# A change to a kernel

A Trainium2 kernel in Tile. Each change is traced through the code before it is run; then its result is given, and at the end why.

## The inputs

From the reference program:

~~~python
D_MODEL = 1024
BATCH = 1
SEQ = 1024
DEPTH = 1
DEC_BATCH = 1
DEC_SEQ = 32
PAST_LEN = 512
CHUNK = 64
Q_BLOCK = 128
H_A = 8
NOPE = 64
ROPE = 32
DV = 64
Q_RANK = 384
KV_RANK = 256
ROPE_BASE = 10000.0
H_B = 8
D_HB = 64
D_FF = 2816
CONV_W = 3
EPS = 1e-6
NEG = -1e30
MLA_SCALE = (NOPE + ROPE) ** -0.5
SB_SCALE = D_HB ** -0.5
IN_SPLITS = [int(v) for v in np.cumsum([Q_RANK, KV_RANK, ROPE, H_B * D_HB, H_B * D_HB, H_B * D_HB, D_MODEL])]
N_IN = Q_RANK + KV_RANK + ROPE + 3 * H_B * D_HB + 2 * D_MODEL
kernel_name = "mla_stickbreaking_gated_hybrid_streaming_step"
_drawn_inputs = setup_inputs
def setup_inputs(seed: int = 0) -> dict:
    key = jax.random.key(seed)
    ks = iter(jax.random.split(key, 40))
    nrm = lambda shape, s=1.0: jax.random.normal(next(ks), shape, jnp.float32) * s
    gain = lambda n: 1.0 + nrm((DEPTH, n), 0.05)
    L = DEPTH
    return {
        "x_prompt": nrm((BATCH, SEQ, D_MODEL)),
        "x_sample": nrm((DEC_BATCH, DEC_SEQ, D_MODEL)),
        "cache_mla_ckv": nrm((L, DEC_BATCH, PAST_LEN, KV_RANK)),
        "cache_mla_krope": nrm((L, DEC_BATCH, PAST_LEN, ROPE)),
        "cache_sb_k": nrm((L, DEC_BATCH, PAST_LEN, H_B, D_HB)),
        "cache_sb_v": nrm((L, DEC_BATCH, PAST_LEN, H_B, D_HB)),
        "state_ffn_conv": nrm((L, DEC_BATCH, CONV_W - 1, 2 * D_FF)),
        "c_prompt": nrm((BATCH, D_MODEL)),
        "c_sample": nrm((DEC_BATCH, D_MODEL)),
        "w_ada": nrm((L, D_MODEL, 6 * D_MODEL), D_MODEL ** -0.5),
        "b_ada": nrm((L, 6 * D_MODEL), 0.01),
        "g_pre_mix": gain(D_MODEL),
        "g_post_mix": gain(D_MODEL),
        "g_pre_ffn": gain(D_MODEL),
        "g_post_ffn": gain(D_MODEL),
        "w_in": nrm((L, D_MODEL, N_IN), D_MODEL ** -0.5),
        "g_q_lat": gain(Q_RANK),
        "w_uq": nrm((L, Q_RANK, H_A * (NOPE + ROPE)), Q_RANK ** -0.5),
        "g_kv_lat": gain(KV_RANK),
        "w_uk": nrm((L, KV_RANK, H_A * NOPE), KV_RANK ** -0.5),
        "w_uv": nrm((L, KV_RANK, H_A * DV), KV_RANK ** -0.5),
        "w_proj_a": nrm((L, H_A * DV, D_MODEL), (H_A * DV) ** -0.5),
        "w_proj_b": nrm((L, H_B * D_HB, D_MODEL), (H_B * D_HB) ** -0.5),
        "w_out": nrm((L, D_MODEL, D_MODEL), D_MODEL ** -0.5),
        "w_up": nrm((L, D_MODEL, 2 * D_FF), D_MODEL ** -0.5),
        "conv_w": nrm((L, CONV_W, 2 * D_FF), CONV_W ** -0.5),
        "conv_b": nrm((L, 2 * D_FF), 0.01),
        "w_down": nrm((L, D_FF, D_MODEL), D_FF ** -0.5),
    }
def setup_inputs(seed=0):
    import zlib
    import numpy as np
    out = dict(_drawn_inputs(seed))
    spreads = {}
    factors = {'cache_mla_krope': 2.693, 'b_ada': 3.413, 'g_q_lat': 8.0, 'conv_b': 8.0}
    for name, (base, spread) in spreads.items():
        noise = np.random.default_rng([zlib.crc32(name.encode()), seed]).standard_normal(out[name].shape)
        drawn = base * np.exp(spread * noise) if base else spread * noise
        out[name] = __import__('jax').numpy.asarray(drawn.astype(out[name].dtype))
    for name, factor in factors.items():
        out[name] = (out[name] * factor).astype(out[name].dtype)
    return out
~~~

## The kernel

This version passes the check below. Parts that the changes do not touch are left out, as marked.

~~~python
import numpy as np
from contextlib import ExitStack
import concourse.bass as bass
import concourse.tile as tile
from concourse import mybir
F32 = mybir.dt.float32
F32R = mybir.dt.float32r
BF16 = mybir.dt.bfloat16
AF = mybir.ActivationFunctionType
ALU = mybir.AluOpType
AX = mybir.AxisListType
PSUM = bass.MemoryType.PSUM
DRAM = bass.MemoryType.DRAM
P = 128
D = 1024
KT = 8
TP = 1024
TS = 32
T = TP + TS
NB = 352
PAST = 512
KS = PAST + TS
# ... lines 23 to 28 left out
BIG = 1056
class K:
    def __init__(self, tc, a, ctx):
        self.tc, self.nc, self.a, self.ctx = tc, tc.nc, a, ctx
        self.n = 0
# ... lines 34 to 40 stand in the diff
        return self.tl(self.ps, [P, 512], F32, tag)
    def hi(self, out, in_, scale=1.0):
        self.nc.scalar.activation(out, in_, AF.Identity, scale=scale)
    def lo(self, out, full, hi):
        self.nc.vector.tensor_tensor(out, full, hi.bitcast(F32), ALU.subtract)
    def mm3(self, ps, lh, ll, rh, rl, start, stop):
        m = self.nc.tensor.matmul
        m(ps, lh, rh, start=start, stop=False)
        m(ps, lh, rl, start=False, stop=False)
        m(ps, ll, rh, start=False, stop=stop)
    def wload(self, parts):
        nc = self.nc
        raw = self.tl(self.W, [P, 1024], F32, "wr")
        for c0, n, src, k in parts:
            nc.sync.dma_start(raw[:, c0 : c0 + n].rearrange("p (k c) -> p k c", k=k), src)
        return raw
    def wsplit(self, raw, n=1024):
        h = self.tl(self.W, [P, 1024], F32R, "wh")
        l = self.tl(self.W, [P, 1024], F32R, "wl")
        self.hi(h[:, :n], raw[:, :n])
        self.lo(l[:, :n], raw[:, :n], h[:, :n])
        return h, l
# ... lines 63 to 69 left out
    def sumsq(self, src, rows, pool, tag, width=1024):
# ... lines 71 to 74 left out
    def consts(self):
# ... lines 76 to 79 left out
        self.ps = self.ctx.enter_context(self.tc.tile_pool(name="ps", bufs=2, space=PSUM))
        self.dr = self.ctx.enter_context(self.tc.tile_pool(name="scratch", bufs=1, space=DRAM))
        self.W = self.ctx.enter_context(self.tc.tile_pool(name="w", bufs=2))
        def ct(shape, dt=F32, name="c"):
# ... lines 84 to 97 left out
        self.mq = ct([1, P], BF16)
        nc.vector.memset(self.mq[:, 0:64], 1.0)
        nc.vector.memset(self.mq[:, 64:128], 0.0)
        self.mk64 = ct([1, 64], BF16)
# ... lines 102 to 116 left out
        ps = self.bank("tr")
# ... lines 118 to 125 left out
        ps = self.bank("tr")
# ... lines 127 to 129 left out
    def ada_prep(self, tp):
# ... lines 131 to 134 left out
        sg = self.tl(tp, [16, P], F32, "sg")
        nc.scalar.activation(sg, cr, AF.Exp, scale=-1.0)
        nc.vector.tensor_scalar(sg, sg, 1.0, None, ALU.add)
        nc.vector.reciprocal(sg, sg)
        nc.vector.tensor_tensor(sg, sg, cr, ALU.mult)
        ps = self.bank("tr")
        nc.tensor.transpose(ps[:, :16], sg, self.idt[:16, :16])
        self.cT = self.cp.tile([P, 8, 32], F32, name="cT")
        nc.vector.memset(self.cT, 0.0)
        nc.vector.tensor_copy(self.cT[:, :, 0:2], ps[:, 0:16].rearrange("p (j k) -> p k j", j=2))
        self.gtd = self.dr.tile([2, 2, D], F32, name="gtd")
# ... lines 146 to 163 stand in the diff
            tr = self.bank("tr")
            for c in range(2):
                nc.tensor.transpose(tr[:, c * P : c * P + P], self.acc[:, c * P : c * P + P], self.idt)
            nc.vector.tensor_copy(
                self.adaT[:, v].rearrange("p (j c) e -> p c j e", j=4),
                tr[:, 0:256].rearrange("p (c j r) -> p c j r", c=2, j=4)[:, :, :, 0:2],
            )
            if v in (1, 4):
                self.gain(self.g1 if v == 1 else self.g2, v, 0 if v == 1 else 8)
            if v in (2, 5):
                for j in range(4):
                    nc.gpsimd.dma_start(self.gtd[v // 3, :, j * 256 : j * 256 + 256], self.acc[32 * j : 32 * j + 2])
        del self.ada_todo[:n]
# ... lines 177 to 217 left out
        ps = self.bank("tr")
# ... lines 219 to 222 left out
    def new_H(self):
        self.Hp = self.tc.alloc_tile_pool(name=self.nm("H"), bufs=1, side="right")
        self.Hh = [self.Hp.tile([P, T], F32R, name=self.nm("hh")) for _ in range(KT)]
        self.Hl = [self.Hp.tile([P, T], F32R, name=self.nm("hl")) for _ in range(KT)]
    def stage_h(self):
# ... lines 228 to 230 left out
        with self.tc.tile_pool(name="st_h", bufs=2) as tp, self.tc.tile_pool(name="wada", bufs=8) as wp:
# ... lines 232 to 249 left out
    def mtile(self, wh, wl, xh, xl, blocks, nk, tag="mm"):
        for c0, n in blocks:
# ... lines 252 to 256 left out
    BLK = ((0, NB), (NB, NB), (2 * NB, NB))
    def w_in_tile(self, c0):
        raw = self.wload([(0, 1024, self.a["w_in"][0, :, c0 : c0 + P].rearrange("(k p) c -> p k c", p=P), 8)])
        h, l = self.wsplit(raw)
        v = lambda t: t.rearrange("p (k c) -> p k c", k=8)
        return v(h), v(l)
    def to_natural(self, f, outs, ev):
        nc = self.nc
        for t0 in (0, 4, 8):
            tr = self.bank("tr")
            n = 4 if t0 < 8 else 1
            for j in range(n):
# ... lines 269 to 275 stand in the diff
        Qo = self.tl(self.Sp, [P, TP], F32R, "Q")
        wh, wl = self.w_in_tile(q0)
        for c0, n, ps in self.mtile(wh, wl, self.Hh, self.Hl, self.BLK, KT):
            m = min(n, TP - c0)
            c = slice(c0, c0 + m)
            self.hi(Qe[0:64, c], ps[0:64, :m], 0.125)
            self.hi(Qo[64:128, c], ps[64:128, :m], 0.125)
            st = nc.vector.scalar_tensor_tensor
            st(Qe[64:128, c], ps[0:64, :m], 0.125, Qe[0:64, c].bitcast(F32), ALU.mult, ALU.subtract)
            st(Qo[0:64, c], ps[64:128, :m], 0.125, Qo[64:128, c].bitcast(F32), ALU.mult, ALU.subtract)
            if m < n:
                nc.scalar.mul(self.qsb[:, p], ps[:, m:n], 0.125)
        KHe = self.tl(self.Sp, [P, TP], F32R, "KH")
        KHo = self.tl(self.Sp, [P, TP], F32R, "KH")
        KL = self.tl(self.Sp, [P, TP], F32R, "KL")
        kf = self.tl(self.At, [P, BIG], F32, "big")
        wh, wl = self.w_in_tile(k0)
        for c0, n, ps in self.mtile(wh, wl, self.Hh, self.Hl, self.BLK, KT):
            nc.scalar.copy(kf[:, c0 : c0 + n], ps[:, :n])
        s = slice(0, TP)
        nc.vector.tensor_copy(KHe[0:64, s], kf[0:64, s])
        nc.vector.tensor_copy(KHo[64:128, s], kf[64:128, s])
        self.lo(KL[0:64, s], kf[0:64, s], KHe[0:64, s])
        self.lo(KL[64:128, s], kf[64:128, s], KHo[64:128, s])
        self.hi(KHe[64:128, s], kf[0:64, s])
        self.hi(KHo[0:64, s], kf[64:128, s])
# ... lines 302 to 308 stand in the diff
                    dst = a[f"sb{name}_p"][0, 0, t0 * P : (t0 + n) * P, pc].rearrange("(j r) h d -> r j (h d)", r=P)
                else:
                    dst = a[f"sb{name}_s"][0, 0, :, pc].rearrange("r h d -> r (h d)").unsqueeze(1)
                nc.gpsimd.dma_start(dst, st[:r, : n * P].rearrange("r (j c) -> r j c", j=n))
                if after:
                    after(st, tr, t0, n, r)
            return ev
        self.to_natural(kf, None, ev_out("k"))
        V = self.tl(self.Sp, [P, 8, 2, P], F32R, "V")
        vf = self.tl(self.At, [P, BIG], F32, "big")
        wh, wl = self.w_in_tile(v0)
        for c0, n, ps in self.mtile(wh, wl, self.Hh, self.Hl, self.BLK, KT):
            nc.scalar.copy(vf[:, c0 : c0 + n], ps[:, :n])
        def vsplit(st, tr, t0, n, r):
            if t0 < 8:
                sv = st.rearrange("r (j h d) -> r j h d", j=4, h=2)
                nc.vector.tensor_copy(V[:, t0 : t0 + 4, :, 0:64], sv)
# ... lines 326 to 334 stand in the diff
            rows = slice(64 * h, 64 * h + 64)
            nc.tensor.matmul(ps[:, :n], Q[:, q], KH[:, c0 : c0 + n], start=True, stop=False)
            if last:
                d = i * P - c0
# ... lines 339 to 363 stand in the diff
        np_ = len(pieces)
        mx = self.tl(self.sm, [P, 2], F32, "mx")
        for i, (ps, c0, n) in enumerate(pieces):
            nc.vector.tensor_reduce(mx[:, i : i + 1], ps[:, :n], AX.X, ALU.max, negate=True)
# ... lines 368 to 373 left out
        for i, (ps, c0, n) in enumerate(pieces):
            nc.scalar.activation(B[:, c0 : c0 + n], ps[:, :n], AF.Exp, bias=m, accum_out=sm[:, i : i + 1])
        s = sm[:, 0:1]
        rc = self.tl(self.sm, [P, 1], F32, "rc")
        if np_ == 2:
            nc.vector.tensor_tensor(rc, sm[:, 0:1], sm[:, 1:2], ALU.add)
            s = rc
        ri = self.tl(self.sm, [P, 1], F32, "ri")
# ... lines 382 to 388 stand in the diff
            for i in (2 * u, 2 * u + 1):
                w = (i + 1) * P
                np_ = 1 if w <= 512 else 2
                n = w // np_
                pieces = []
                for j in range(np_):
                    ps = self.tl(self.ps, [P, 512], F32, "s")
                    score(h, ps, i, j * n, max(n, 256), j == np_ - 1)
                    pieces.append((ps, j * n, n))
                at.append(weights(pieces, w))
            pv = self.tl(self.ps, [P, 512], F32, "pv")
            for jb in range(0, 2 * u + 2, 2):
                diag = jb == 2 * u
                tr = self.bank("tr")
                c0 = P if diag else 0
                for s in range(2):
                    b = jb + 1 - s
                    for q in range(2):
                        if b <= 2 * u + q:
                            nc.tensor.transpose(tr[:, (2 * s + q) * P : (2 * s + q + 1) * P],
                                                at[q][:, b * P : b * P + P], self.idt)
                if diag:
                    ph, pl = self.PTd[self.ptd_i % len(self.PTd)]
                    self.ptd_i += 1
                else:
                    ph = self.tl(self.At, [P, 512], F32R, "PTh")
                    pl = self.tl(self.At, [P, 512], F32R, "PTl")
                self.hi(ph[:, c0:], tr[:, c0:])
                self.lo(pl[:, c0:], tr[:, c0:], ph[:, c0:])
# ... lines 418 to 429 stand in the diff
        tr = self.bank("tr")
        for j in range(4):
            nc.tensor.transpose(tr[:, j * P : j * P + P], B[:, j * P : j * P + P], self.idt)
        nc.scalar.copy(PT[:, 0:512], tr)
        tr = self.bank("tr")
        nc.tensor.transpose(tr[:TS, :P], B[:, 512:544], self.idt)
        nc.scalar.copy(PT[:TS, 512:640], tr[:TS, :P])
        return PT
    def pv_sample(self, PT, b, vals, os):
        nc = self.nc
        for pp in range(2):
            pv = self.tl(self.ps, [P, 512], F32, "pv")
            for kt in range(5):
                r = P if kt < 4 else TS
                nc.tensor.matmul(pv[:, :64], vals(kt, pp), PT[:r, kt * P + pp * 64 : kt * P + pp * 64 + 64],
                                 start=kt == 0, stop=kt == 4)
            for h in range(2):
                nc.vector.tensor_copy(os[64 * h : 64 * h + 64, 2 * b + pp, :],
# ... lines 448 to 455 stand in the diff
            nc.vector.tensor_copy(QZ[r, :, 32 * h : 32 * h + 32], self.qsb[r])
        for b in range(2):
            hs = slice(4 * b, 4 * b + 4)
            ck = self.tl(self.At, [P, TP], F32, "A")
# ... lines 460 to 465 stand in the diff
            for pp in range(2):
                tr = self.bank("tr")
                for t in range(4):
                    c = t * 256 + pp * P
                    nc.tensor.transpose(tr[:, t * P : t * P + P], ck[:, c : c + P], self.idt)
                nc.scalar.copy(KT_[pp][:, :PAST], tr)
                nc.vector.tensor_copy(KT_[pp][:, PAST:KS], self.ksb[:, 2 * b + pp])
            pieces = []
            for j in range(2):
                ps = self.tl(self.ps, [P, 512], F32, "s")
                for pp in range(2):
                    c = j * 272
                    r = slice(64 * pp, 64 * pp + 64)
                    nc.tensor.matmul(ps[r, :272], QZ[:, 2 * b + pp], KT_[pp][:, c : c + 272], start=True, stop=j == 0)
                    if j == 1:
                        nc.tensor.matmul(ps[r, :272], self.idb[:, r], self.msk[:, P : P + 272],
                                         start=False, stop=True)
                pieces.append((ps, j * 272, 272))
            B = self.sb_weights(pieces, KS)
            PT = self.ptrans_sample(B)
# ... lines 486 to 492 stand in the diff
        nc = self.nc
# ... lines 494 to 509 stand in the diff
            l = self.At.tile([P, 512], F32R, name=self.nm("ptd"), bufs=1)
            for x in (h, l):
# ... lines 512 to 545 stand in the diff
            nc.vector.tensor_tensor(u, r, r, ALU.mult)
            nc.vector.tensor_tensor(u, u, v, ALU.mult)
            nc.vector.tensor_scalar(u, u, -0.5, 1.5, ALU.mult, ALU.add)
            nc.vector.tensor_tensor(r, r, u, ALU.mult)
            for k, x in enumerate(f):
                y = x[:, c0 : c0 + w]
# ... lines 552 to 571 stand in the diff
                    nc.vector.tensor_copy(x[:, c0 : c0 + n_], ps[:, :n_])
            return f
# ... lines 574 to 580 stand in the diff
                    for k in range(2):
                        x = fc[k][:, (t + j) * P : (t + j) * P + r]
                        nc.tensor.transpose(tr[:r, j * 256 + k * P : j * 256 + k * P + P], x, self.idt)
                nc.scalar.copy(st[:r, : n * 256], tr[:r, : n * 256])
                if t < 8:
                    nc.gpsimd.dma_start(a["ckv_p"][0, 0, t * P : (t + 2) * P].rearrange("(j r) c -> r j c", r=P),
                                        st.rearrange("r (j c) -> r j c", j=2))
                else:
                    nc.gpsimd.dma_start(a["ckv_s"][0, 0], st[:r, :256])
            for k in range(2):
                self.hi(self.CPh[k], fc[k][:, :TP])
                self.lo(self.CPl[k], fc[k][:, :TP], self.CPh[k])
                nc.vector.tensor_copy(self.CN[:, k * TS : k * TS + TS], fc[k][:, TP:T])
# ... lines 594 to 596 left out
        raw = self.wload([(0, 256, a["w_in"][0, :, 640:672].rearrange("(k p) c -> p k c", p=P), 8)])
        h = self.tl(self.W, [P, 1024], F32R, "wh")
        l = self.tl(self.W, [P, 1024], F32R, "wl")
        rv = raw[:, 0:256].rearrange("p (k c) -> p k c", k=8)
        hv, lv = (x.rearrange("p (k c) -> p k c", k=8) for x in (h, l))
        for c in range(2):
# ... lines 603 to 625 stand in the diff
                            st[:, 0:256].rearrange("r (t c) -> r t c", t=8))
        nc.gpsimd.dma_start(a["krope_s"][0, 0], st[:TS, 256:288])
        fq = latent(0, 3)
        self.lat_norm(fq, 16, 384)
# ... lines 630 to 636 stand in the diff
                              a["cache_mla_krope"][0, 0].rearrange("(t p) c -> p t c", p=P))
# ... lines 638 to 676 stand in the diff
            ])
            h = self.tl(self.W, [P, 1024], F32R, "wh")
            l = self.tl(self.W, [P, 1024], F32R, "wl")
            rq = raw[:, 0:576].rearrange("p (k h c) -> p k h c", k=3, h=2)
            hq, lq = (x[:, 0:768].rearrange("p (k h c) -> p k h c", k=3, h=2) for x in (h, l))
            for d0, s0, n in ((0, 0, 96), (96, 80, 16), (112, 64, 16)):
                for e in range(2):
                    self.hi(hq[:, :, e, d0 : d0 + n], rq[:, :, e, s0 : s0 + n])
                    self.lo(lq[:, :, e, d0 : d0 + n], rq[:, :, e, s0 : s0 + n], hq[:, :, e, d0 : d0 + n])
# ... lines 686 to 727 stand in the diff
        KSm = M.tile([P, 4, KS], F32, name="KSm")
        VSm = [M.tile([P, 5, 256], F32, name=f"VSm{i}") for i in range(2)]
        CSh = self.CSh = [M.tile([P, KS], F32R, name=self.nm("CSh")) for _ in range(2)]
        CSl = self.CSl = [M.tile([P, KS], F32R, name=self.nm("CSl")) for _ in range(2)]
        cc = self.tl(self.At, [P, TP], F32, "A")
        nc.sync.dma_start(cc.rearrange("p (t c) -> p t c", t=4),
                          a["cache_mla_ckv"][0, 0].rearrange("(t p) c -> p t c", p=P))
        for k in range(2):
            tr = self.bank("tr")
            for t in range(4):
                nc.tensor.transpose(tr[:, t * P : t * P + P], cc[:, t * 256 + k * P : t * 256 + k * P + P], self.idt)
            self.hi(CSh[k][:, :PAST], tr)
# ... lines 740 to 743 left out
        raw = self.wload([(0, 1024, a["w_uk"][0].rearrange("(k p) c -> p k c", p=P), 2)])
        hk, lk = (x.rearrange("p (k c) -> p k c", k=2) for x in self.wsplit(raw))
        for p in range(4):
            pc = slice(p * P, p * P + P)
            for c0, n, ps in self.mtile(hk[:, :, pc], lk[:, :, pc], CSh, CSl, ((0, 272), (272, 272)), 2):
                nc.scalar.copy(KSm[:, p, c0 : c0 + n], ps[:, :n])
        raw = self.wload([(0, 1024, a["w_uv"][0].rearrange("(k p) c -> p k c", p=P), 2)])
        hv, lv = (x.rearrange("p (k c) -> p k c", k=2) for x in self.wsplit(raw))
        for t in range(5):
            r = P if t < 4 else TS
            tk = slice(t * P, t * P + r)
            ps = self.bank("mm")
            for k in range(2):
# ... lines 757 to 770 stand in the diff
                pieces.append((ps, j * 272, 272))
            PT = self.ptrans_sample(self.mla_weights(pieces, KS))
            def vals(kt, pp):
                r = P if kt < 4 else TS
                return VSm[b][:r, kt, pp * P : pp * P + P]
            self.pv_sample(PT, b, vals, os)
        nc.gpsimd.dma_start(self.oad[:, :, TP:T].rearrange("k p t -> p k t"), os)
        M.release()
    def natural(self, facc, lhs, ws, first, done=None):
        nc = self.nc
        n = 0
        for t in range(8):
            tk = slice(t * P, t * P + P)
# ... lines 784 to 795 left out
    def natural_s(self, facc, lhs, ws, first, done=None):
        nc = self.nc
        ps = self.bank("pv")
        mm = [(x, w) for x, wl in zip(lhs, ws) for w in wl]
# ... lines 800 to 831 left out
    def stage_merge(self):
# ... lines 833 to 835 left out
        E3 = self.tc.alloc_tile_pool(name="mrg3", bufs=2)
        O = self.tc.alloc_tile_pool(name="mrgo", bufs=1, side="right")
        OT = {}
        for nm, d in (("b", self.obd), ("a", self.oad)):
# ... lines 840 to 848 left out
        def nat(done=None):
# ... lines 850 to 857 left out
        for m in range(KT):
            mc = slice(m * P, (m + 1) * P)
            raw = self.wload([(0, 512, a["w_proj_a"][0, :, mc].rearrange("(k p) c -> p k c", p=P), 4),
# ... lines 861 to 883 left out
            raw = self.tl(self.W, [P, D], F32, "wr")
# ... lines 885 to 891 left out
        tmp = self.tl(E3, [P, T], F32, "t")[:, :D]
# ... lines 893 to 918 left out
    def stage_ffn(self):
# ... lines 920 to 922 left out
        F = self.tc.alloc_tile_pool(name="ffn", bufs=2)
        UW = 1060
        YW = 1058
        pend = []
        def up(ch):
            ys = []
            for s in range(2):
                cc = s * NCH + ch
                raw = self.wload([(0, 1024, a["w_up"][0, :, cc * P : cc * P + P].rearrange("(k p) c -> p k c", p=P),
# ... lines 932 to 953 left out
            gh = self.tl(F, [P, TP], F32R, "gh")
            gl = self.tl(F, [P, TP], F32R, "gl")
# ... lines 956 to 959 left out
            raw = self.tl(F, [P, D], F32, "dr")
# ... lines 961 to 973 left out
        tr = self.bank("tr")
        st = self.tl(F, [P, UW], F32, "ue")[:44, :512]
# ... lines 976 to 982 left out
        tmp = self.tl(self.W, [P, D], F32, "wr")
        Gs, tmps, xs = (self.tl(F, [P, 256], F32, g) for g in ("Gs", "tmps", "xs"))
        self.gate_rows(1, "g_post_ffn", G, Gs, tmp, tmps)
        def done(t):
# ... lines 987 to 992 left out
            x = self.tl(F, [P, UW], F32, "ue")[:, :D]
            nc.sync.dma_start(x, self.x1d[t])
            self.post(f, self.rstd(self.sumsq(f, P, F, "y", YW), D, P), G, x)
            nc.gpsimd.dma_start(a["y_p"][0, t * P : t * P + P], f)
        down(N - 1, done)
        F.release()
        F1.release()
        self.Hp.release()
# ... lines 1001 to 1010 stand in the diff
    with ExitStack() as ctx:
        K(tc, a, ctx).run()
_INS = ["x_prompt", "x_sample", "cache_mla_ckv", "cache_mla_krope", "cache_sb_k", "cache_sb_v", "state_ffn_conv",
        "c_prompt", "c_sample", "w_ada", "b_ada", "g_pre_mix", "g_post_mix", "g_pre_ffn", "g_post_ffn", "w_in",
        "g_q_lat", "w_uq", "g_kv_lat", "w_uk", "w_uv", "w_proj_a", "w_proj_b", "w_out", "w_up", "conv_w", "conv_b",
        "w_down"]
_OUTS = [("y_p", (1, TP, D)), ("y_s", (1, TS, D)),
         ("ckv_p", (1, 1, TP, 256)), ("krope_p", (1, 1, TP, 32)), ("sbk_p", (1, 1, TP, 8, 64)),
         ("sbv_p", (1, 1, TP, 8, 64)), ("conv_p", (1, 1, 2, 2 * FF)),
         ("ckv_s", (1, 1, TS, 256)), ("krope_s", (1, 1, TS, 32)), ("sbk_s", (1, 1, TS, 8, 64)),
         ("sbv_s", (1, 1, TS, 8, 64)), ("conv_s", (1, 1, 2, 2 * FF))]
# ... lines 1022 to 1047 left out
    for i, (n, shape) in enumerate(_OUTS):
# ... lines 1049 to 1053 left out
~~~

## The check

Each version is built for the chip and then run in the instruction-level simulator with its race detector on. The run must end, and the outputs must be finite and agree with the reference within bounds. A version can fail by a data race, a semaphore race, a deadlock, NaN or inf, wrong values, a read of memory that it has not written, or a refusal by the build. The simulator fills memory that was never written with NaN and refuses most reads of bytes that still belong to an earlier tile. Tile gives a tile its slot at its first write; tiles of one tag take their slots in the order in which the code first writes them, while other ready work may be reordered; a deadlock over slots is found when the kernel is built.

## Change 1, to the kernel above

~~~diff
--- before.py
+++ after.py
@@ -34,7 +34,7 @@
     def nm(self, s):
         self.n += 1
         return f"{s}_{self.n}"
-    BUFS = {"A": 6, "Q": 3, "big": 3, "t": 6, "gh": 3, "gl": 3, "ada": 1}
+    BUFS = {"A": 5, "QX": 3, "nl": 5, "f": 3, "t": 6, "gh": 3, "gl": 3, "ada": 1}
     def tl(self, pool, shape, dt=F32, tag=None):
         return pool.tile(shape, dt, tag=tag, name=self.nm(tag or "t"), bufs=self.BUFS.get(tag))
     def bank(self, tag):
@@ -146,18 +146,20 @@
         self.ada_todo = [(v, k) for v in range(6) for k in range(KT)]
     def ada_step(self, n, pool, tp):
         nc, a = self.nc, self.a
-        for v, k in self.ada_todo[:n]:
-            if k == 0:
-                self.acc = self.tl(tp, [P, 256], F32, "ada")
+        for i in range(0, n, 2):
+            ps = self.bank("mm")
+            for v, k in self.ada_todo[i : i + 2]:
+                if k == 0:
+                    self.acc = self.tl(tp, [P, 256], F32, "ada")
+                    for j in range(4):
+                        c = v * D + j * 256
+                        nc.sync.dma_start(self.acc[32 * j : 32 * j + 32],
+                                          a["b_ada"][0, c : c + 256].partition_broadcast(32))
+                w = self.tl(pool, [P, D], F32, "wr")
+                nc.sync.dma_start(w, a["w_ada"][0, k * P : (k + 1) * P, v * D : (v + 1) * D])
                 for j in range(4):
-                    c = v * D + j * 256
-                    nc.sync.dma_start(self.acc[32 * j : 32 * j + 32], a["b_ada"][0, c : c + 256].partition_broadcast(32))
-            w = self.tl(pool, [P, D], F32, "wr")
-            nc.sync.dma_start(w, a["w_ada"][0, k * P : (k + 1) * P, v * D : (v + 1) * D])
-            ps = self.bank("mm")
-            for j in range(4):
-                nc.tensor.matmul(ps[32 * j : 32 * j + 32, :256], self.cT[:, k], w[:, j * 256 : j * 256 + 256],
-                                 start=True, stop=True)
+                    nc.tensor.matmul(ps[32 * j : 32 * j + 32, :256], self.cT[:, k], w[:, j * 256 : j * 256 + 256],
+                                     start=k % 2 == 0, stop=k % 2 == 1)
             nc.vector.tensor_tensor(self.acc, self.acc, ps[:, :256], ALU.add)
             if k < KT - 1:
                 continue
@@ -269,7 +271,7 @@
                 r = P if t0 < 8 else TS
                 nc.tensor.transpose(tr[:r, j * P : j * P + P], f[:, (t0 + j) * P : (t0 + j) * P + r], self.idt)
             ev(tr, t0, n, P if t0 < 8 else TS)
-    def sb_pair(self, p):
+    def sb_project(self, p):
         nc, a = self.nc, self.a
         q0, k0, v0 = 672 + p * P, 672 + 512 + p * P, 672 + 1024 + p * P
         Qe = self.tl(self.Sp, [P, TP], F32R, "Q")
@@ -302,7 +304,7 @@
         nc.gpsimd.tensor_copy(self.ksb[:, p], kf[:, TP:T])
         def ev_out(name, after=None):
             def ev(tr, t0, n, r):
-                st = self.tl(self.Sp, [P, 512], F32, "nat")
+                st = self.tl(self.X, [P, 512], F32, "nat")
                 nc.scalar.copy(st[:r, : n * P], tr[:r, : n * P])
                 pc = slice(2 * p, 2 * p + 2)
                 if t0 < 8:
@@ -326,9 +328,11 @@
                 nc.vector.tensor_tensor(V[:, t0 : t0 + 4, :, 64:128], sv,
                                         V[:, t0 : t0 + 4, :, 0:64].bitcast(F32), ALU.subtract)
             else:
-                nc.gpsimd.tensor_copy(self.vsb[:, p * P : p * P + P], st[:r, :P])
+                nc.gpsimd.dma_start(self.vsbd[:, p * P : p * P + P], st[:r, :P])
         self.to_natural(vf, None, ev_out("v", vsplit))
-        o = self.tl(self.At, [P, BIG], F32, "big")
+        return Qe, Qo, KHe, KHo, KL, V
+    def sb_attend(self, p, Qe, Qo, KHe, KHo, KL, V):
+        nc = self.nc
         def score(h, ps, i, c0, n, last):
             q = slice(i * P, (i + 1) * P)
             Q, KH = (Qe, KHe) if h == 0 else (Qo, KHo)
@@ -339,25 +343,23 @@
                 nc.tensor.matmul(ps[:, d : d + P], self.idb, self.msk[:, 0:P], start=False, stop=False)
             nc.tensor.matmul(ps[:, :n], Q[rows, q], KL[rows, c0 : c0 + n], start=False, stop=True)
         for h in range(2):
-            self.attend(h, score, self.sb_weights, V, o)
-        nc.gpsimd.dma_start(self.obd[p, :, 0:TP], o[:, 0:TP])
+            self.attend(h, score, self.sb_weights, lambda b: V[:, b, h], self.obd[p])
     def sb_weights(self, pieces, w):
         nc = self.nc
         A = self.tl(self.At, [P, TP], F32, "A")
-        B = self.tl(self.At, [P, TP], F32, "A")
         for ps, c0, n in pieces:
             c = slice(c0, c0 + n)
             nc.scalar.activation(A[:, c], ps[:, :n], AF.Abs)
             nc.scalar.activation(A[:, c], A[:, c], AF.Exp, scale=-1.0)
             nc.scalar.activation(A[:, c], A[:, c], AF.Ln, bias=1.0)
             nc.vector.scalar_tensor_tensor(A[:, c], ps[:, :n], 0.0, A[:, c], ALU.max, ALU.add)
-        nc.vector.tensor_tensor_scan(B[:, w - 1 :: -1] if w == TP else B[:, :w][:, ::-1], A[:, :w][:, ::-1],
-                                     A[:, :w][:, ::-1], 0.0, ALU.add, ALU.bypass)
+        r = A[:, :w][:, ::-1]
+        nc.vector.tensor_tensor_scan(r, r, r, 0.0, ALU.add, ALU.bypass)
         for ps, c0, n in pieces:
             c = slice(c0, c0 + n)
-            nc.vector.tensor_tensor(B[:, c], ps[:, :n], B[:, c], ALU.subtract)
-        nc.scalar.activation(B[:, :w], B[:, :w], AF.Exp)
-        return B
+            nc.vector.tensor_tensor(A[:, c], ps[:, :n], A[:, c], ALU.subtract)
+        nc.scalar.activation(A[:, :w], A[:, :w], AF.Exp)
+        return A
     def mla_weights(self, pieces, w):
         nc = self.nc
         B = self.tl(self.At, [P, TP], F32, "A")
@@ -382,7 +384,7 @@
         nc.vector.reciprocal(ri, s)
         nc.vector.tensor_scalar(B[:, :w], B[:, :w], ri, None, ALU.mult)
         return B
-    def attend(self, h, score, weights, V, o):
+    def attend(self, h, score, weights, vals, od):
         nc = self.nc
         for u in range(4):
             at = []
@@ -418,12 +420,14 @@
                 for s in range(2):
                     b = jb + 1 - s
                     for j, x in enumerate((ph, pl)):
-                        nc.tensor.matmul(pv[:, :256], V[:, b, h], x[:, s * 256 : s * 256 + 256],
+                        nc.tensor.matmul(pv[:, :256], vals(b), x[:, s * 256 : s * 256 + 256],
                                          start=(jb == 0 and s == 0 and j == 0), stop=(diag and s == 1 and j == 1))
-            tmp = self.tl(self.sm2, [P, 256], F32, "otmp")
+            tmp = self.tl(self.At, [P, 256], F32, "otmp")
+            o = self.tl(self.At, [P, 256], F32, "o")
             r, q = slice(64 * h, 64 * h + 64), slice(64 - 64 * h, 128 - 64 * h)
             nc.scalar.copy(tmp[r], pv[q, :256])
-            nc.vector.tensor_tensor(o[r, u * 256 : u * 256 + 256], pv[r, :256], tmp[r], ALU.add)
+            nc.vector.tensor_tensor(o[r], pv[r, :256], tmp[r], ALU.add)
+            nc.gpsimd.dma_start(od[r, u * 256 : u * 256 + 256], o[r])
     def ptrans_sample(self, B):
         nc = self.nc
         PT = self.tl(self.At, [P, TP], F32, "A")
@@ -448,8 +452,8 @@
                                       pv[64 * h : 64 * h + 64, 32 * h : 32 * h + 32])
     def sb_sample(self):
         nc, a = self.nc, self.a
-        os = self.sm2.tile([P, 4, TS], F32, name=self.nm("os"), tag="os", bufs=1)
-        QZ = self.sm2.tile([P, 4, 64], F32, name=self.nm("QZ"), tag="QZ", bufs=1)
+        os = self.At.tile([P, 4, TS], F32, name=self.nm("os"), tag="os", bufs=1)
+        QZ = self.At.tile([P, 4, 64], F32, name=self.nm("QZ"), tag="QZ", bufs=1)
         nc.vector.memset(QZ, 0.0)
         for h in range(2):
             r = slice(64 * h, 64 * h + 64)
@@ -460,6 +464,8 @@
             nc.sync.dma_start(ck.rearrange("p (t c) -> p t c", t=4),
                               a["cache_sb_k"][0, 0, :, hs].rearrange("(t p) h d -> p t (h d)", p=P))
             cv = self.tl(self.At, [P, BIG], F32, "big")
+            vn = self.tl(self.X, [P, 512], F32, "nat")
+            nc.sync.dma_start(vn[:TS, :256], self.vsbd[:, b * 256 : b * 256 + 256])
             nc.sync.dma_start(cv[:, :TP].rearrange("p (t c) -> p t c", t=4),
                               a["cache_sb_v"][0, 0, :, hs].rearrange("(t p) h d -> p t (h d)", p=P))
             KT_ = [self.tl(self.At, [P, TP], F32, "A") for _ in range(2)]
@@ -486,7 +492,7 @@
             def vals(kt, pp):
                 if kt < 4:
                     return cv[:, kt * 256 + pp * P : kt * 256 + pp * P + P]
-                return self.vsb[:, (2 * b + pp) * P : (2 * b + pp + 1) * P]
+                return vn[:TS, pp * P : pp * P + P]
             self.pv_sample(PT, b, vals, os)
         nc.gpsimd.dma_start(self.obd[:, :, TP:T].rearrange("k p t -> p k t"), os)
     def gates(self, ms):
@@ -494,16 +500,16 @@
         for m in ms:
             wh, wl = self.w_in_tile(2208 + m * P)
             if self.ada_todo:
-                self.ada_step(2, self.W, self.At)
+                self.ada_step(2, self.W, self.X)
             for c0, n, ps in self.mtile(wh, wl, self.Hh, self.Hl, self.BLK, KT):
-                g = self.tl(self.At, [P, 512], F32, "nat")
+                g = self.tl(self.X, [P, 512], F32, "nat")
                 nc.vector.tensor_copy(g[:, :n], ps[:, :n])
                 nc.gpsimd.dma_start(self.gd[m, :, c0 : c0 + n], g[:, :n])
     def att_pools(self):
         nc = self.nc
-        self.sm2 = self.At = self.tc.alloc_tile_pool(name="att", bufs=2)
+        self.At = self.tc.alloc_tile_pool(name="att", bufs=2)
         self.PTd = []
-        z = self.tl(self.sm2, [P, 256], F32, "otmp")[:, :P]
+        z = self.tl(self.At, [P, 256], F32, "otmp")[:, :P]
         nc.vector.memset(z, 0.0)
         for i in range(1):
             h = self.At.tile([P, 512], F32R, name=self.nm("ptd"), bufs=1)
@@ -512,34 +518,45 @@
                 nc.vector.tensor_copy(x[:, 0:P], z)
             self.PTd.append((h, l))
         self.ptd_i = 0
-        self.obd = self.dr.tile([4, P, T], F32, name="obd")
-        self.oad = self.dr.tile([4, P, T], F32, name="oad")
-        self.gd = self.dr.tile([16, P, T], F32, name="gd")
-        self.x1d = self.dr.tile([8, P, D], F32, name="x1d")
-        self.x1s = self.dr.tile([P, 256], F32, name="x1s")
-    def stage_sb(self):
-        S = self.Sp = self.tc.alloc_tile_pool(name="sb", bufs=2)
-        self.qsb = S.tile([P, 4, TS], F32, name="qsb", bufs=1)
-        self.ksb = S.tile([P, 4, TS], F32, name="ksb", bufs=1)
-        self.vsb = S.tile([TS, 512], F32, name="vsb", bufs=1)
+    def scratch(self):
+        d = lambda n, shape, dt=F32: self.dr.tile(shape, dt, name=n)
+        self.obd = d("obd", [4, P, T])
+        self.oad = d("oad", [4, P, T])
+        self.gd = d("gd", [16, P, T])
+        self.x1d = d("x1d", [8, P, D])
+        self.x1s = d("x1s", [P, 256])
+        self.vsbd = d("vsbd", [TS, 512])
+        self.qd = d("qd", [8, 2, P, TP], F32R)
+        self.kd = d("kd", [4, 2, P, TP], F32R)
+        self.vd = d("vd", [8, P, 8, P], F32R)
+    def stage_attention(self):
+        self.att_pools()
+        S = self.Sp = self.tc.alloc_tile_pool(name="sb", bufs=1)
+        self.qsb = self.Y.tile([P, 4, TS], F32, name="qsb")
+        self.ksb = self.Y.tile([P, 4, TS], F32, name="ksb")
         for p in range(4):
-            self.sb_pair(p)
-            self.gates(range(4 * p, 4 * p + 4))
+            t = self.sb_project(p)
+            self.sb_attend(p, *t)
+            for h in range(2):
+                self.mla_attend(2 * p + h)
+            self.gates(range(4 + 3 * p, 7 + 3 * p))
+        self.Sp.release()
         self.sb_sample()
-        self.Sp.release()
+        self.mla_sample(self.QZm, self.QRm)
+        self.At.release()
+        self.Hp.release()
+        self.X.release()
+        self.Y.release()
     def lat_norm(self, f, g0, n):
         nc = self.nc
-        sl = lambda: self.tl(self.At, [P, 512], F32, "nat")[:, :NB]
+        sl = lambda: self.tl(self.Lp, [P, NB], F32, "nl")
         for c0, w in self.BLK:
             ps = self.bank("mm")
-            sq = self.tl(self.At, [P, TP], F32, "A")
-            sq2 = self.tl(self.At, [P, TP], F32, "A")
             for k, x in enumerate(f):
-                d = sq if k < 2 else sq2
-                d = d[:, (k % 2) * 512 : (k % 2) * 512 + w]
+                d = sl()
                 nc.scalar.activation(d, x[:, c0 : c0 + w], AF.Square)
                 nc.tensor.matmul(ps[:, :w], self.ones, d, start=k == 0, stop=k == len(f) - 1)
-            v, r, u = sq[:, :w], sq[:, 512 : 512 + w], sl()
+            v, r, u = sl(), sl(), sl()
             nc.scalar.activation(v, ps[:, :w], AF.Identity, bias=self.epsc, scale=1.0 / n)
             nc.scalar.activation(r, v, AF.Ln)
             nc.scalar.activation(r, r, AF.Exp, scale=-0.5)
@@ -552,20 +569,24 @@
                 nc.vector.scalar_tensor_tensor(y, y, self.gvT[:, g0 + k : g0 + k + 1], r, ALU.mult, ALU.mult)
     def stage_lat(self):
         nc, a = self.nc, self.a
-        L = self.Lp = self.tc.alloc_tile_pool(name="lat", bufs=1)
-        t1 = lambda w, dt=F32R: L.tile([P, w], dt, name=self.nm("lat"))
+        Y = self.Y = self.tc.alloc_tile_pool(name="y", bufs=1)
+        X = self.X = self.tc.alloc_tile_pool(name="x", bufs=2)
+        L = self.Lp = self.tc.alloc_tile_pool(name="lat", bufs=2)
+        t1 = lambda w, dt=F32R: L.tile([P, w], dt, name=self.nm("lat"), bufs=1)
         self.QLh = [t1(T) for _ in range(3)]
         self.QLl = [t1(T) for _ in range(3)]
         self.CPh = [t1(TP) for _ in range(2)]
         self.CPl = [t1(TP) for _ in range(2)]
-        self.CN = t1(2 * TS, F32)
-        self.KR = t1(TP + KS, F32)
-        self.QZm = L.tile([P, 4, 64], F32, name="QZm")
-        self.QRm = L.tile([P, 8, TS], F32, name="QRm")
+        self.KH = Y.tile([P, TP], F32R, name="KHm")
+        self.KLo = Y.tile([P, TP], F32R, name="KLm")
+        self.CN = Y.tile([P, 2 * TS], F32, name="CN")
+        self.KRs = Y.tile([P, KS], F32, name="KRs")
+        self.QZm = Y.tile([P, 4, 64], F32, name="QZm")
+        self.QRm = Y.tile([P, 8, TS], F32, name="QRm")
         def latent(m0, n):
             f = []
             for m in range(m0, m0 + n):
-                x = self.tl(self.At, [P, T], F32, "big")
+                x = self.tl(L, [P, T], F32, "f")
                 f.append(x)
                 wh, wl = self.w_in_tile(m * P)
                 for c0, n_, ps in self.mtile(wh, wl, self.Hh, self.Hl, self.BLK, KT):
@@ -574,7 +595,7 @@
         def ckv_out():
             for t in range(0, 9, 2):
                 tr = self.bank("tr")
-                st = self.tl(self.At, [P, 512], F32, "nat")
+                st = self.tl(X, [P, 512], F32, "nat")
                 r = P if t < 8 else TS
                 n = 2 if t < 8 else 1
                 for j in range(n):
@@ -603,23 +624,22 @@
             for d0, s0, n in ((32 * c, 0, 32), (64 + 32 * c, 16, 16), (80 + 32 * c, 0, 16)):
                 self.hi(hv[:, :, d0 : d0 + n], rv[:, :, s0 : s0 + n])
                 self.lo(lv[:, :, d0 : d0 + n], rv[:, :, s0 : s0 + n], hv[:, :, d0 : d0 + n])
-        KR = self.KR
+        KR = self.tl(L, [P, T], F32, "f")
         for c0, n, ps in self.mtile(hv, lv, self.Hh, self.Hl, self.BLK, KT):
-            tab = self.tl(self.At, [P, TP], F32, "A")
-            ta, tb = tab[:, :512], tab[:, 512:]
-            ct = self.tl(self.At, [P, 512], F32, "nat")
+            ta, tb = (self.tl(L, [P, NB], F32, "nl") for _ in range(2))
+            ct = self.tl(X, [P, 512], F32, "nat")
             nc.sync.dma_start(ct[:, :n], a["k_ropek"][:, c0 : c0 + n])
             nc.vector.tensor_tensor(ta[64:128, :n], ps[0:64, :n], ct[0:64, :n], ALU.mult)
             nc.vector.tensor_tensor(tb[64:128, :n], ps[64:128, :n], ct[64:128, :n], ALU.mult)
-            w = min(n, TP - c0)
-            nc.vector.tensor_tensor(KR[64:128, c0 : c0 + w], ta[64:128, :w], tb[64:128, :w], ALU.add)
-            if w < n:
-                nc.vector.tensor_tensor(KR[64:128, TP + PAST :], ta[64:128, w:n], tb[64:128, w:n], ALU.add)
+            nc.vector.tensor_tensor(KR[64:128, c0 : c0 + n], ta[64:128, :n], tb[64:128, :n], ALU.add)
+        self.hi(self.KH[64:128], KR[64:128, :TP])
+        self.lo(self.KLo[64:128], KR[64:128, :TP], self.KH[64:128])
+        nc.vector.tensor_copy(self.KRs[64:128, PAST:KS], KR[64:128, TP:T])
         tr = self.bank("tr")
         for t in range(9):
-            c, r = (t * P, P) if t < 8 else (TP + PAST, TS)
+            c, r = t * P, P if t < 8 else TS
             nc.tensor.transpose(tr[:r, t * 32 : t * 32 + 32], KR[64:96, c : c + r], self.idt[64:96, 64:96])
-        st = self.tl(self.At, [P, 512], F32, "nat")
+        st = self.tl(X, [P, 512], F32, "nat")
         nc.scalar.copy(st[:, 0:256], tr[:, 0:256])
         nc.scalar.copy(st[:TS, 256:288], tr[:TS, 256:288])
         nc.gpsimd.dma_start(a["krope_p"][0, 0].rearrange("(t r) c -> r t c", r=P),
@@ -630,7 +650,7 @@
         for k in range(3):
             self.hi(self.QLh[k], fq[k])
             self.lo(self.QLl[k], fq[k], self.QLh[k])
-        kr = self.tl(self.At, [P, 512], F32, "nat")
+        kr = self.tl(X, [P, 512], F32, "nat")
         nc.vector.memset(kr, 0.0)
         for c in range(2):
             nc.sync.dma_start(kr.rearrange("p (t c) -> p t c", t=4)[:, :, 64 + 32 * c : 96 + 32 * c],
@@ -638,39 +658,34 @@
         tr = self.bank("tr")
         for t in range(4):
             nc.tensor.transpose(tr[:, t * P : t * P + P], kr[:, t * P : t * P + P], self.idt)
-        nc.scalar.copy(self.KR[64:128, TP : TP + PAST], tr[64:128])
-        self.Hp.release()
-    def stage_mla(self):
-        nc, a = self.nc, self.a
-        M = self.tc.alloc_tile_pool(name="mla", bufs=2, side="right")
+        nc.scalar.copy(self.KRs[64:128, :PAST], tr[64:128])
+        self.mla_project()
+        self.gates(range(4))
+        L.release()
+    def mla_project(self):
+        nc, a, M = self.nc, self.a, self.Lp
         qt = M.tile([P, T], F32, name="qt", bufs=1)
         nc.sync.dma_start(qt, a["k_ropeq"])
         QZ, QR = self.QZm, self.QRm
         nc.vector.memset(QZ, 0.0)
-        self.KH = [M.tile([P, TP], F32R, name=self.nm("KH"), bufs=1) for _ in range(2)]
-        self.KLo = [M.tile([P, TP], F32R, name=self.nm("KL"), bufs=1) for _ in range(2)]
-        for i in range(2):
-            self.hi(self.KH[i][64:128], self.KR[64:128, :TP])
-            self.lo(self.KLo[i][64:128], self.KR[64:128, :TP], self.KH[i][64:128])
-        Vs = None
+        for hf in range(2):
+            raw = self.wload([(0, 512, a["w_uv"][0, :, hf * 256 : hf * 256 + 256]
+                               .rearrange("(k p) c -> p k c", p=P), 2)])
+            h, l = self.wsplit(raw, 512)
+            for t in range(0, 8, 2):
+                ps = self.bank("mm")
+                V = self.tl(M, [P, 2, 4, P], F32R, "V")
+                for j in range(2):
+                    tk = slice((t + j) * P, (t + j + 1) * P)
+                    for k in range(2):
+                        self.mm3(ps[:, j * 256 : j * 256 + 256], self.CPh[k][:, tk], self.CPl[k][:, tk],
+                                 h[:, k * 256 : k * 256 + 256], l[:, k * 256 : k * 256 + 256], k == 0, k == 1)
+                pv = ps.rearrange("r (j h d) -> r j h d", j=2, h=4)
+                self.hi(V[:, :, :, 0:64], pv)
+                self.lo(V[:, :, :, 64:128], pv, V[:, :, :, 0:64])
+                for e in range(4):
+                    nc.gpsimd.dma_start(self.vd[4 * hf + e, :, t : t + 2], V[:, :, e])
         for p in range(4):
-            if p % 2 == 0:
-                hf = p // 2
-                raw = self.wload([(0, 512, a["w_uv"][0, :, hf * 256 : hf * 256 + 256]
-                                   .rearrange("(k p) c -> p k c", p=P), 2)])
-                h, l = self.wsplit(raw, 512)
-                Vs = [self.tl(M, [P, 8, 2, P], F32R, "V") for _ in range(2)]
-                for t in range(0, 8, 2):
-                    ps = self.bank("mm")
-                    for j in range(2):
-                        tk = slice((t + j) * P, (t + j + 1) * P)
-                        for k in range(2):
-                            self.mm3(ps[:, j * 256 : j * 256 + 256], self.CPh[k][:, tk], self.CPl[k][:, tk],
-                                     h[:, k * 256 : k * 256 + 256], l[:, k * 256 : k * 256 + 256], k == 0, k == 1)
-                    pv = ps.rearrange("r (j q h d) -> r j q h d", j=2, q=2, h=2)
-                    for q in range(2):
-                        self.hi(Vs[q][:, t : t + 2, :, 0:64], pv[:, :, q])
-                        self.lo(Vs[q][:, t : t + 2, :, 64:128], pv[:, :, q], Vs[q][:, t : t + 2, :, 0:64])
             raw = self.wload([
                 (0, 576, a["w_uq"][0, :, p * 192 : p * 192 + 192].rearrange("(k p) c -> p k c", p=P), 3),
                 (576, 256, a["w_uk"][0, :, p * P : p * P + P].rearrange("(k p) c -> p k c", p=P), 2),
@@ -686,42 +701,48 @@
             self.hi(h[:, 768:1024], raw[:, 576:832])
             self.lo(l[:, 768:1024], raw[:, 576:832], h[:, 768:1024])
             hk, lk = (x[:, 768:1024].rearrange("p (k c) -> p k c", k=2) for x in (h, l))
-            QH, QL = [], []
             for e in range(2):
-                qh = self.tl(M, [P, TP], F32R, "QH")
-                ql = self.tl(M, [P, TP], F32R, "QL")
-                qf = self.tl(self.At, [P, BIG], F32, "big")
+                qh = self.tl(M, [P, TP], F32R, "QX")
+                ql = self.tl(M, [P, TP], F32R, "QX")
+                qf = self.tl(M, [P, T], F32, "f")
                 for c0, n, ps in self.mtile(hq[:, :, e], lq[:, :, e], self.QLh, self.QLl, self.BLK, 3):
                     nc.vector.tensor_tensor(qf[:, c0 : c0 + n], ps[:, :n], qt[:, c0 : c0 + n], ALU.mult)
                 self.hi(qh, qf[:, :TP])
                 self.lo(ql, qf[:, :TP], qh)
                 nc.vector.tensor_copy(QZ[64 * e : 64 * e + 64, p, 32 * e : 32 * e + 32], qf[0:64, TP:T])
                 nc.vector.tensor_copy(QR[64:128, 2 * p + e], qf[64:128, TP:T])
-                QH.append(qh)
-                QL.append(ql)
+                nc.gpsimd.dma_start(self.qd[2 * p + e, 0], qh)
+                nc.gpsimd.dma_start(self.qd[2 * p + e, 1], ql)
+            kh = self.tl(M, [P, TP], F32R, "QX")
+            kl = self.tl(M, [P, TP], F32R, "QX")
             for c0, n, ps in self.mtile(hk, lk, self.CPh, self.CPl, ((0, 512), (512, 512)), 2):
                 c = slice(c0, c0 + n)
-                for e in range(2):
-                    r = slice(64 * e, 64 * e + 64)
-                    self.hi(self.KH[e][0:64, c], ps[r, :n])
-                    self.lo(self.KLo[e][0:64, c], ps[r, :n], self.KH[e][0:64, c])
-            o = self.tl(self.At, [P, BIG], F32, "big")
-            def score(e, ps, i, c0, n, last):
-                q, c = slice(i * P, (i + 1) * P), slice(c0, c0 + n)
-                m = nc.tensor.matmul
-                m(ps[:, :n], QH[e][:, q], self.KH[e][:, c], start=True, stop=False)
-                m(ps[:, :n], QH[e][:, q], self.KLo[e][:, c], start=False, stop=False)
-                if last:
-                    d = i * P - c0 + 64
-                    m(ps[:, d : d + 64], self.mq, self.mk64, start=False, stop=False)
-                m(ps[:, :n], QL[e][:, q], self.KH[e][:, c], start=False, stop=True)
-            for e in range(2):
-                self.attend(e, score, self.mla_weights, Vs[p % 2], o)
-            nc.gpsimd.dma_start(self.oad[p, :, 0:TP], o[:, 0:TP])
-        M.release()
-        self.mla_sample(QZ, QR)
-        self.Lp.release()
-        self.At.release()
+                self.hi(kh[:, c], ps[:, :n])
+                self.lo(kl[:, c], ps[:, :n], kh[:, c])
+            nc.gpsimd.dma_start(self.kd[p, 0], kh)
+            nc.gpsimd.dma_start(self.kd[p, 1], kl)
+    def mla_attend(self, hd):
+        nc = self.nc
+        p, e = hd // 2, hd % 2
+        qh = self.tl(self.Sp, [P, TP], F32R, "QHm")
+        ql = self.tl(self.Sp, [P, TP], F32R, "QLm")
+        V = self.tl(self.Sp, [P, 8, P], F32R, "Vm")
+        rows = slice(64 * e, 64 * e + 64)
+        nc.gpsimd.dma_start(qh, self.qd[hd, 0])
+        nc.gpsimd.dma_start(self.KH[0:64], self.kd[p, 0, rows])
+        nc.gpsimd.dma_start(self.KLo[0:64], self.kd[p, 1, rows])
+        nc.gpsimd.dma_start(ql, self.qd[hd, 1])
+        nc.gpsimd.dma_start(V, self.vd[hd])
+        def score(_, ps, i, c0, n, last):
+            q, c = slice(i * P, (i + 1) * P), slice(c0, c0 + n)
+            m = nc.tensor.matmul
+            m(ps[:, :n], qh[:, q], self.KH[:, c], start=True, stop=False)
+            m(ps[:, :n], qh[:, q], self.KLo[:, c], start=False, stop=False)
+            if last:
+                d = i * P - c0 + 64
+                m(ps[:, d : d + 64], self.mq, self.mk64, start=False, stop=False)
+            m(ps[:, :n], ql[:, q], self.KH[:, c], start=False, stop=True)
+        self.attend(e, score, self.mla_weights, lambda b: V[:, b], self.oad[p])
     def mla_sample(self, QZ, QR):
         nc, a = self.nc, self.a
         M = self.tc.alloc_tile_pool(name="mlas", bufs=1, side="right")
@@ -757,14 +778,14 @@
                 self.mm3(ps[:r], CSh[k][:, tk], CSl[k][:, tk], hv[:, k], lv[:, k], k == 0, k == 1)
             for hf in range(2):
                 nc.scalar.copy(VSm[hf][:r, t], ps[:r, hf * 256 : hf * 256 + 256])
-        os = self.sm2.tile([P, 4, TS], F32, name=self.nm("os"), tag="os", bufs=1)
+        os = self.At.tile([P, 4, TS], F32, name=self.nm("os"), tag="os", bufs=1)
         for b in range(2):
             pieces = []
             for j in range(2):
                 c = slice(j * 272, j * 272 + 272)
                 ps = self.tl(self.ps, [P, 512], F32, "s")
                 nc.tensor.matmul(ps[:, :272], QR[64:128, 4 * b : 4 * b + 4].rearrange("p h q -> p (h q)"),
-                                 self.KR[64:128, TP + j * 272 : TP + j * 272 + 272], start=True, stop=False, skip_group_check=True)
+                                 self.KRs[64:128, c], start=True, stop=False, skip_group_check=True)
                 for pp in range(2):
                     nc.tensor.matmul(ps[64 * pp : 64 * pp + 64, :272], QZ[:, 2 * b + pp], KSm[:, 2 * b + pp, c],
                                      start=False, stop=True, skip_group_check=True)
@@ -1001,10 +1022,9 @@
     def run(self, upto=99):
         self.consts()
         self.stage_h()
-        self.att_pools()
-        self.stage_sb()
+        self.scratch()
         self.stage_lat()
-        self.stage_mla()
+        self.stage_attention()
         self.stage_merge()
         self.stage_ffn()
 def body(tc, a):
~~~

### Trace

1. Hunks in order.
- `BUFS`: drops `Q` (3) and `big` (3), lowers `A` to 5, adds `QX`, `nl`, `f`.
- `ada_step`: two k per PSUM bank "mm", quadrants 32j.
- `sb_pair` is split into `sb_project` and `sb_attend`; "nat" moves to pool `X`; the V sample rows go to DRAM `vsbd`.
- `sb_weights`: in-place scan on one "A" tile.
- `attend`: `vals(b)`, and an output tile "o" stored per u.
- Sample path: `os` and `QZ` in `At`, `vn` reloaded from `vsbd`.
- `gates`: "ada" and "nat" from `X`.
- `scratch`: adds `vsbd`, `qd`, `kd`, `vd`.
- `stage_attention`: pool "sb" now has `bufs=1`; it runs `sb_project`, `sb_attend`, `mla_attend`, gates.
- `lat_norm` and `stage_lat`: pools Y, X, L; tags "nl" and "f"; `KRs`.
- `mla_project` and `mla_attend`: projections spilled to DRAM and reloaded.
- `mla_sample` and `run`: reads `KRs`; new stage order.

2. Does the paired accumulation in `ada_step` hold? For k=0 the four matmuls use `start=k % 2 == 0`, one per quadrant 32j; k=1 adds with start False and stop True. The Trainium skill's PSUM page says a starting matmul clears the bank times the quadrants it writes, so j=1 does not clear j=0. In `gates` the step is 2, so the pairs are (0,1) through (6,7). `acc` is created at k=0 before the add. The last pair leaves k=7, which passes `if k < KT - 1`. The counts passed by `stage_h` are on lines left out. The gate calls number 4 + 4*3 = 16, and 32 steps cover v=2 to 5, so `acc` lives in `X` throughout. Nothing printed breaks here.

3. Is the in-place scan legal? `r = A[:, :w][:, ::-1]` is both input and output, with the same element at each trip. The input element w-1 is read before its result is written, and the next trip reads w-2. The access is full overlap at equal positions, one pass, so no element is consumed after being replaced. The subtract that follows reads `ps` and the same A columns. No fault is found.

4. Do the latent tags suffice? "f" has 3: `fc` takes 2, `KR` the third, and `fq` takes 3 after those finish. "nl" has 5: `d` dies after its matmul, and v, r, u need three. "QX" has 3: `qh` and `ql` are both ended by stores, then `kh` and `kl` likewise. Each needs two at once. These rotate.

5. Who writes the new reads? `KRs[64:128, PAST:KS]` is written by the copy from `KR`, and `[:PAST]` by the copy from `tr`. `KH[64:128]` is written in `stage_lat` and rows 0:64 by the DMA from `kd[p, 0, rows]`, whose 64 rows are the head's half of `kh`. `vd[4 * hf + e, :, t : t + 2]` covers t = 0, 2, 4, 6. `vsbd[:, p * P : p * P + P]` covers 512 columns before `sb_sample`. All are written under those names.

6. Now the pool slots in `stage_attention`. The pool is `S = self.Sp = self.tc.alloc_tile_pool(name="sb", bufs=1)`. `tl` passes `bufs=self.BUFS.get(tag)`. The new dictionary has no "Q" and no "KH", so `get` gives None and the pool's own count, 1, applies. Before, "Q" had 3 and "KH" had 2 from the pool.

The unchanged body takes `Qe = self.tl(self.Sp, [P, TP], F32R, "Q")` and `Qo = self.tl(self.Sp, [P, TP], F32R, "Q")`: two tiles, one slot.

Could `Qe` be finished before `Qo` is first written? `Qe` is read by `score` for h=0 in `sb_attend`. That work would have to run ahead of the write of `Qo`.

7. Run the projection by hand for p=0. `BLK` has three blocks: (0,352), (352,352), (704,352). Each takes its `ps` from `mtile` with tag "mm", and the `ps` pool has `bufs=2` with no "mm" entry in `BUFS`.
- Block 0: `self.hi(Qe[0:64, c], ...)` gives `Qe` the only slot. `self.hi(Qo[64:128, c], ps[64:128, :m], 0.125)` must wait until `Qe` is released. Block 0's bank stays held, since that read of it is outstanding.
- Block 1: `Qe[0:64]` columns 352:704 can be written; the `Qo` read of this bank is held too. Both "mm" slots are now held.
- Block 2: its matmuls need an "mm" slot, which comes only when block 0's bank is released, hence after the `Qo` write.
- `Qe` columns 704:1024 are written from block 2, and `Qe` is released only after all its accessors, these and the h=0 scores included.

The cycle is: `Qo` waits for `Qe`'s release; that waits for block 2; block 2 waits for a bank; the bank waits for `Qo`. Reordering other ready work cannot open it, because every edge is a data or slot need. Even with more banks, `Qe` would be held until scores late in the program.

8. Is the same true for "KH"? `KHe` and `KHo` share one slot. `self.hi(KHe[64:128, s], kf[0:64, s])` needs only `kf`, and the h=0 scores read `KL` rows 0:64, derived from `KHe`. Running those ahead could in principle free it, but only after the `Qe` cycle is solved. So this place is secondary.

9. Remaining places. "A" with 5: `sb_sample` holds `ck`, two `KT_`, B and PT, five at most. "big" with the pool's 2: `kf` and `vf`, enough. `At` sits below `Sp` and is released after it; `Hp` is on the right. The full space total cannot be formed, because the constants are left out; the lat stage's printed tiles, H and W come to about 197,000 of about 212,800 bytes, more than 5 KiB below.

10. Weighing: the slot cycle on "Q" is present on every schedule and would be found when the kernel is built, before any simulated value matters. A space refusal is possible but not shown. The forecast is a deadlock over the single "Q" slot of pool "sb".

Verdict before the run: it deadlocks (chance of passing: 4 in 100).

### Result

The version deadlocked.

~~~text
DeadlockException: Deadlock detected!
Tile QHm_654_3618 (needed by I-3621, InstDMACopy from kernel.py::731) is waiting for a slot of tag 'QHm' of pool 'sb' (bufs=1); all of that tag's slots are held by QHm_561_3320.
Tile QLm_655_3619 (needed by I-3624, InstDMACopy from kernel.py::734) is waiting for a slot of tag 'QLm' of pool 'sb' (bufs=1); all of that tag's slots are held by QLm_562_3321.
Tile Vm_656_3620 (needed by I-3625, InstDMACopy from kernel.py::735) is waiting for a slot of tag 'Vm' of pool 'sb' (bufs=1); all of that tag's slots are held by Vm_563_3322.
Tile ada_1133_5808 (needed by I-5809, InstDMACopy from kernel.py::156) is waiting for a slot of tag 'ada' of pool 'x' (bufs=1); all of that tag's slots are held by ada_751_3923.
Tile wh_442_2672 (needed by I-2674, InstActivation from kernel.py::43) is waiting for a slot of tag 'wh' of pool 'w' (bufs=2); all of that tag's slots are held by wh_418_2460, wh_428_2558.
Tile wr_752_3928 (needed by I-3929, InstDMACopy from kernel.py::159) is waiting for a slot of tag 'wr' of pool 'w' (bufs=2); all of that tag's slots are held by wr_441_2670, wr_747_3916.
Tile Q_416_2457 (needed by I-2490, InstActivation from kernel.py::43) is waiting for a slot of tag 'Q' of pool 'sb' (bufs=1); all of that tag's slots are held by Q_415_2456.
Tile mm_422_2522 (needed by I-2523, InstMatmult from kernel.py::48) is waiting for a slot of tag 'mm' of pool 'ps' (bufs=2); all of that tag's slots are held by mm_420_2464, mm_421_2493.
If the tiles on a line above must be live at the same time, raise bufs= for their tag or give some of them another tag.
  line 1070, in kernel: with tile.TileContext(nc) as tc:
~~~

## Trying a fix

Step 7 found this fault: Q_416_2457 waits for the one slot of tag 'Q' that Q_415_2456 holds, and mm_422_2522 waits behind mm_420_2464 and mm_421_2493. Two slots are needed. `KHe` and `KHo` (step 8) share the slip, so "KH" gets two as well.

~~~diff
--- before.py
+++ after.py
@@ -35,5 +35,5 @@
         self.n += 1
         return f"{s}_{self.n}"
-    BUFS = {"A": 5, "QX": 3, "nl": 5, "f": 3, "t": 6, "gh": 3, "gl": 3, "ada": 1}
+    BUFS = {"A": 5, "Q": 2, "KH": 2, "QX": 3, "nl": 5, "f": 3, "t": 6, "gh": 3, "gl": 3, "ada": 1}
     def tl(self, pool, shape, dt=F32, tag=None):
         return pool.tile(shape, dt, tag=tag, name=self.nm(tag or "t"), bufs=self.BUFS.get(tag))
~~~

Both tiles of each pair get a slot, so every bank of the projection can be drained. The two slots add 8,192 bytes: printed attention tiles, W and H then total 198,784 bytes per partition, against 202,624 in the passing version's `stage_sb`, so space should hold. The other waits look downstream of Q. What remains is that the paired `ada_step` groups, the in-place scan and the DRAM spills have never been simulated. Chance of passing: 77 in 100.

The patched version passed the check.

The run confirms that the patched version builds and passes in simulation; it was not run on a chip. For the check, the patch cures the fault: both query tiles can now be live, and the rest of the change stays. It adds no order and gives up no overlap of the change, only 8,192 bytes per partition. The "KH" slot was not tested alone, so its need is not proven.

## Why change 1 failed

The rule comes from the message and from Tile's slot handling: a tag has `bufs` slots, and when all of them are held a new tile waits until an older one has no accessor left. In `tl`, a tag without an entry in `BUFS` takes its pool's count. Before the change, `"Q": 3` and the pool's `bufs=2` for "KH" protected these lines.

On a chip. The build stops while the instructions are being ordered, so no program exists and nothing reaches a chip.

The trace in hindsight. The forecast of a deadlock was right. Steps 6 and 7 decided it, and both hold. Step 2 rests on left-out lines for the steps taken in `stage_h`: 48 less 32 leaves 16, which is not printed. Step 9's sum lacks the left-out constants, as it says; the printed part recounts to 197,120 bytes with `qsb` and `ksb`. The patched version, which differs only in `BUFS`, settles the space doubt of step 10 and, for the check, the paired accumulation and the in-place scan. Step 8's doubt on "KH" alone stays untested, since the patched version gives that tag two slots.

To carry over. When a change lowers a pool's `bufs` or drops a tag from a table of counts, recount for each tag left on the default how many tiles the unchanged body keeps live at once. Include the PSUM banks that a blocked writer keeps held.
